# A change to a kernel

A Trainium2 kernel in Tile for eight cores. Each change is traced through the code before it is run; then its result is given, and at the end why.

## The reference

~~~python
import jax, jax.numpy as jnp
from jax import lax
import numpy as np
D_MODEL = 1024
BATCH = 1
SEQ = 512
DEPTH = 2
N_MIXERS = 2
CHUNK = 64
RMS_EPS = 1e-6
RWKV_HEAD = 64
RWKV_HEADS = D_MODEL // RWKV_HEAD
DECAY_LORA = max(32, int(round(1.8 * D_MODEL ** 0.5 / 32)) * 32)
A_LORA = max(32, int(round(1.8 * D_MODEL ** 0.5 / 32)) * 32)
GATE_LORA = max(32, int(round(0.6 * D_MODEL ** 0.8 / 32)) * 32)
GN_EPS = 64e-5
N_SHIFT_MIX = 6
SGU_BLOCK = 128
D_SGU = D_MODEL
SGU_GROUPS = 8
SGU_GROUP_DIM = D_SGU // SGU_GROUPS
LN_EPS = 1e-5
D_FF = -(-8 * D_MODEL // (3 * 256)) * 256
N_A = (DEPTH + 1) // N_MIXERS + (0 if N_MIXERS == 2 else 0)
N_B = DEPTH // N_MIXERS
kernel_name = "rwkv7_sgu_interleaved_sandwich_trunk"
def _rmsnorm(x, g):
    x32 = x.astype(jnp.float32)
    y = x32 * lax.rsqrt(jnp.mean(x32 * x32, axis=-1, keepdims=True) + RMS_EPS)
    return (y * g.astype(jnp.float32)).astype(x.dtype)
def _token_shift(x):
    return jnp.pad(x[:, :-1], ((0, 0), (1, 0), (0, 0)))
def _rwkv7_scan(r, w, k, v, a, b):
    B, T, H, N = r.shape
    def step(S, inp):
        r_t, w_t, k_t, v_t, a_t, b_t = inp
        sa = jnp.einsum('bhij,bhj->bhi', S, a_t)
        S = (S * w_t[:, :, None, :]
             + sa[..., None] * b_t[:, :, None, :]
             + v_t[..., None] * k_t[:, :, None, :])
        y = jnp.einsum('bhij,bhj->bhi', S, r_t)
        return S, y
    xs = tuple(jnp.moveaxis(t, 1, 0) for t in (r, w, k, v, a, b))
    S0 = jnp.zeros((B, H, N, N), jnp.float32)
    _, y = lax.scan(step, S0, xs)
    return jnp.moveaxis(y, 0, 1)
def _rwkv7_time_mix(x, mix, w_rkv, w0, w1, w2, a0, a1, a2, g1, g2,
                    k_k, k_a, r_k, gn_w, gn_b, w_o):
    B, T, D = x.shape
    H, N = RWKV_HEADS, RWKV_HEAD
    f32 = jnp.float32
    xx = _token_shift(x) - x
    xs = x[None] + xx[None] * mix[:, None, None, :]
    r, k, v = jnp.einsum('cbtd,cde->cbte', xs[:3], w_rkv)
    xw, xa, xg = xs[3], xs[4], xs[5]
    w_raw = (w0 + jnp.tanh(xw @ w1) @ w2).astype(f32)
    w_log = -jax.nn.softplus(-w_raw) - 0.5
    decay = jnp.exp(-jnp.exp(w_log))
    a = jax.nn.sigmoid(a0 + (xa @ a1) @ a2)
    g = jax.nn.sigmoid(xg @ g1) @ g2
    heads = lambda t: t.reshape(B, T, H, N).astype(f32)
    kk = heads(k * k_k)
    kk = kk / jnp.maximum(jnp.sqrt(jnp.sum(kk * kk, axis=-1, keepdims=True)), 1e-12)
    k = k * (1.0 + (a - 1.0) * k_a)
    r_h, k_h, v_h, a_h = heads(r), heads(k), heads(v), heads(a)
    y = _rwkv7_scan(r_h, decay.reshape(B, T, H, N), k_h, v_h, -kk, kk * a_h)
    mu = jnp.mean(y, axis=-1, keepdims=True)
    var = jnp.mean(jnp.square(y - mu), axis=-1, keepdims=True)
    y = (y - mu) * lax.rsqrt(var + GN_EPS)
    y = y * gn_w.reshape(H, N).astype(f32) + gn_b.reshape(H, N).astype(f32)
    y = y + jnp.sum(r_h * k_h * r_k.astype(f32), axis=-1, keepdims=True) * v_h
    y = y.reshape(B, T, D).astype(x.dtype)
    return (y * g) @ w_o
def _sgu_mixer(x, w_in, b_in, ln_w, ln_b, ws, bs, w_out):
    B, T, D = x.shape
    h = jax.nn.gelu(x @ w_in + b_in, approximate=False)
    u, v = jnp.split(h, 2, axis=-1)
    v32 = v.astype(jnp.float32)
    mu = jnp.mean(v32, axis=-1, keepdims=True)
    var = jnp.mean(jnp.square(v32 - mu), axis=-1, keepdims=True)
    v = ((v32 - mu) * lax.rsqrt(var + LN_EPS) * ln_w.astype(jnp.float32)
         + ln_b.astype(jnp.float32)).astype(x.dtype)
    n_blk = T // SGU_BLOCK
    vb = v.reshape(B, n_blk, SGU_BLOCK, SGU_GROUPS, SGU_GROUP_DIM)
    chunk_id = jnp.arange(SGU_BLOCK) // CHUNK
    mask = chunk_id[None, :] <= chunk_id[:, None]
    ws_m = jnp.where(mask[None], ws, jnp.zeros((), ws.dtype))
    s = jnp.einsum('gij,bnjgc->bnigc', ws_m, vb) + bs.T[None, None, :, :, None]
    s = s.reshape(B, T, D_SGU)
    return (u * s) @ w_out
def _swiglu(x, w_gate, w_up, w_down):
    return (jax.nn.silu(x @ w_gate) * (x @ w_up)) @ w_down
def setup_float32(seed: int = 0) -> dict:
    key = jax.random.key(0)
    ks = jax.random.split(key, 32)
    D = D_MODEL
    nrm = lambda k, shape, scale: jax.random.normal(k, shape, jnp.float32) * scale
    return {
        "x": nrm(ks[0], (BATCH, SEQ, D), 1.0),
        "norm_gains": 1.0 + nrm(ks[1], (DEPTH, 4, D), 0.1),
        "rwkv_mix": jax.random.uniform(ks[2], (N_A, N_SHIFT_MIX, D), jnp.float32),
        "rwkv_w_rkv": nrm(ks[3], (N_A, 3, D, D), D ** -0.5),
        "rwkv_w0": jax.random.uniform(ks[4], (N_A, D), jnp.float32, -6.5, -1.5),
        "rwkv_w1": nrm(ks[5], (N_A, D, DECAY_LORA), D ** -0.5),
        "rwkv_w2": nrm(ks[6], (N_A, DECAY_LORA, D), 0.5 * DECAY_LORA ** -0.5),
        "rwkv_a0": nrm(ks[7], (N_A, D), 0.1),
        "rwkv_a1": nrm(ks[8], (N_A, D, A_LORA), D ** -0.5),
        "rwkv_a2": nrm(ks[9], (N_A, A_LORA, D), 0.5 * A_LORA ** -0.5),
        "rwkv_g1": nrm(ks[10], (N_A, D, GATE_LORA), D ** -0.5),
        "rwkv_g2": nrm(ks[11], (N_A, GATE_LORA, D), GATE_LORA ** -0.5),
        "rwkv_k_k": 0.85 + nrm(ks[12], (N_A, D), 0.05),
        "rwkv_k_a": 1.0 + nrm(ks[13], (N_A, D), 0.05),
        "rwkv_r_k": -0.04 + nrm(ks[14], (N_A, RWKV_HEADS, RWKV_HEAD), 0.02),
        "rwkv_gn_w": 1.0 + nrm(ks[15], (N_A, D), 0.1),
        "rwkv_gn_b": nrm(ks[16], (N_A, D), 0.02),
        "rwkv_w_o": nrm(ks[17], (N_A, D, D), D ** -0.5),
        "sgu_w_in": nrm(ks[18], (N_B, D, 2 * D_SGU), D ** -0.5),
        "sgu_b_in": nrm(ks[19], (N_B, 2 * D_SGU), 0.02),
        "sgu_ln_w": 1.0 + nrm(ks[20], (N_B, D_SGU), 0.1),
        "sgu_ln_b": nrm(ks[21], (N_B, D_SGU), 0.02),
        "sgu_ws": nrm(ks[22], (N_B, SGU_GROUPS, SGU_BLOCK, SGU_BLOCK), SGU_BLOCK ** -0.5),
        "sgu_bs": 1.0 + nrm(ks[23], (N_B, SGU_GROUPS, SGU_BLOCK), 0.1),
        "sgu_w_out": nrm(ks[24], (N_B, D_SGU, D), D_SGU ** -0.5),
        "ffn_w_gate": nrm(ks[25], (DEPTH, D, D_FF), D ** -0.5),
        "ffn_w_up": nrm(ks[26], (DEPTH, D, D_FF), D ** -0.5),
        "ffn_w_down": nrm(ks[27], (DEPTH, D_FF, D), D_FF ** -0.5),
    }
def reference_float32(x, norm_gains,
              rwkv_mix, rwkv_w_rkv, rwkv_w0, rwkv_w1, rwkv_w2, rwkv_a0, rwkv_a1, rwkv_a2,
              rwkv_g1, rwkv_g2, rwkv_k_k, rwkv_k_a, rwkv_r_k, rwkv_gn_w, rwkv_gn_b, rwkv_w_o,
              sgu_w_in, sgu_b_in, sgu_ln_w, sgu_ln_b, sgu_ws, sgu_bs, sgu_w_out,
              ffn_w_gate, ffn_w_up, ffn_w_down):
    for i in range(DEPTH):
        j = i // N_MIXERS
        h = _rmsnorm(x, norm_gains[i, 0])
        if i % N_MIXERS == 0:
            h = _rwkv7_time_mix(h, rwkv_mix[j], rwkv_w_rkv[j], rwkv_w0[j], rwkv_w1[j],
                                rwkv_w2[j], rwkv_a0[j], rwkv_a1[j], rwkv_a2[j], rwkv_g1[j],
                                rwkv_g2[j], rwkv_k_k[j], rwkv_k_a[j], rwkv_r_k[j],
                                rwkv_gn_w[j], rwkv_gn_b[j], rwkv_w_o[j])
        else:
            h = _sgu_mixer(h, sgu_w_in[j], sgu_b_in[j], sgu_ln_w[j], sgu_ln_b[j],
                           sgu_ws[j], sgu_bs[j], sgu_w_out[j])
        x = x + _rmsnorm(h, norm_gains[i, 1])
        h = _rmsnorm(x, norm_gains[i, 2])
        h = _swiglu(h, ffn_w_gate[i], ffn_w_up[i], ffn_w_down[i])
        x = x + _rmsnorm(h, norm_gains[i, 3])
    return x
_drawn_inputs = setup_float32
def setup_float32(seed=0):
    import zlib
    import numpy as np
    out = dict(_drawn_inputs(seed))
    spreads = {}
    factors = {'rwkv_w1': 3.001,
     'rwkv_w2': 2.974,
     'rwkv_gn_b': 2.967,
     'sgu_b_in': 4.129,
     'sgu_ln_b': 7.808}
    for name, (base, spread) in spreads.items():
        noise = np.random.default_rng([zlib.crc32(name.encode()), seed]).standard_normal(out[name].shape)
        drawn = base * np.exp(spread * noise) if base else spread * noise
        out[name] = __import__('jax').numpy.asarray(drawn.astype(out[name].dtype))
    for name, factor in factors.items():
        out[name] = (out[name] * factor).astype(out[name].dtype)
    return out
def setup_inputs():
    return {k: jnp.asarray(v).astype(jnp.bfloat16) for k, v in setup_float32(0).items()}
def reference(**inputs):
    out = reference_float32(**{k: v.astype(jnp.float32) for k, v in inputs.items()})
    return jax.tree.map(lambda v: v.astype(jnp.bfloat16), out)
~~~

## The kernel

This version passes the check below. Parts that the changes do not touch are left out, as marked.

~~~python
import math
import ml_dtypes
import numpy as np
from concourse import mybir
import concourse.bass as bass
F32 = mybir.dt.float32
BF = mybir.dt.bfloat16
AF = mybir.ActivationFunctionType
OP = mybir.AluOpType
ALL = ("core_a", "core_b", "hbm")
GROUPS = [list(range(8))]
def input_shard_spec():
    return {
# ... lines 14 to 25 left out
        "sgu_ln_w": (None, ALL),
# ... lines 27 to 33 left out
def kernel(tc, ins, outs):
    nc = tc.nc
    out = outs[0]
    V, S, PE, PL, SP = nc.vector, nc.scalar, nc.tensor, nc.gpsimd, nc.sync
    LAM = math.exp(-0.5)
    from contextlib import ExitStack
    with tc.sbuf_pool(name="sb", bufs=1) as pool, tc.psum_pool(name="ps", bufs=8) as pp, ExitStack() as es:
# ... lines 41 to 43 left out
        def sb(shape, dt=BF, name=None, tag=None):
            cnt[0] += 1
            name = name or f"t{cnt[0]}"
            return cur[0].tile(shape, dt, name=name, tag=tag or name)
        def keep(shape, dt=BF, name=None):
            return pool.tile(shape, dt, name=name)
        def ps(shape=(128, 512), dt=F32):
            cnt[0] += 1
            return pp.tile(list(shape), dt, name=f"ps{cnt[0]}", tag="ps")
        LNE, EXT, SIL, GEL = "natural_log_exp_and_others", "exp_and_others", "silu_and_others", "gelu_and_others"
        SETOF = {AF.Ln: (LNE,), AF.Exp: (LNE, EXT), AF.Tanh: (EXT,), AF.Silu: (SIL,), AF.Gelu: (GEL,)}
        tstate = {"set": None, "last": None, "pre": None}
        def nosync(a, b, why):
            tc.add_manual_dep(a.ins, b.ins.name, mybir.DependencyInfo(mybir.DependencyClass.NoSync, mybir.DependencyReason.DATA), reason=why)
        def table(name):
            p_ = S.preload_act_table_set(name)
            for q_ in tstate["last"] or []:
                nosync(p_, q_, "table order")
            tstate.update(set=name, last=[p_], pre=p_)
        def act(o, i, f, **kw):
            if f in SETOF and tstate["set"] not in SETOF[f]:
                table(SETOF[f][0])
            r_ = S.activation(o, i, f, **kw)
            if f in SETOF:
                nosync(r_, tstate["pre"], "table set")
                tstate["last"].append(r_)
            return r_
        sched = {mybir.EngineType.PE, mybir.EngineType.Activation, mybir.EngineType.DVE, mybir.EngineType.Pool}
        with tc.manual_schedule(engines=sched):
            ones = keep([128, 128], name="ones")
            V.memset(ones[:], 1.0)
            ident = keep([128, 128], name="ident")
            PL.affine_select(ident[:], ones[:], pattern=[[1, 128]], compare_op=OP.is_equal, fill=0.0, base=0, channel_multiplier=-1)
# ... lines 77 to 79 left out
            SP.dma_start(x_sb[:], ins["x"][0])
            rows = sb([14, 1024], name="rows")
            S.dma_start(rows[0:8, :], ins["norm_gains"].rearrange("i n d -> (i n) d"))
            SP.dma_start(rows[8:14, :], ins["rwkv_mix"][0])
# ... lines 84 to 86 left out
            S.dma_start(wl1[:], ins["rwkv_w1"][0].rearrange("(p k) e -> p k e", p=128))
            table(LNE)
            SP.dma_start(al1[:], ins["rwkv_a1"][0].rearrange("(p k) e -> p k e", p=128))
            SP.dma_start(gl1[:], ins["rwkv_g1"][0].rearrange("(p k) e -> p k e", p=128))
            wr = sb([128, 24, 128], name="wr")
            def load_wr(c):
                SP.dma_start(wr[:, c * 8:c * 8 + 8, :], ins["rwkv_w_rkv"][0, c].rearrange("(p k) e -> p k e", p=128))
# ... lines 94 to 96 left out
            for i, n in enumerate(["rwkv_w0", "rwkv_a0", "rwkv_k_k", "rwkv_k_a"]):
                SP.dma_start(vrow[i:i + 1, 0, :], ins[n][:, :])
            lvm = sb([128, 12, 64], name="lvm")
            wa2 = sb([128, 128], name="wa2")
            eps6 = keep([128, 1], F32, name="eps6")
# ... lines 102 to 115 left out
            zer = keep([128, 128], name="zer")
# ... lines 117 to 122 left out
            V.scalar_tensor_tensor(cen[:], blk[:], -1.0 / 64, ident[:], OP.mult, OP.add)
# ... lines 124 to 128 left out
            epsl = keep([128, 1], F32, name="epsl")
            V.memset(epsl[:], 1e-5)
# ... lines 131 to 143 left out
            SP.dma_start(lvm[:].rearrange("p a b -> p (a b)"), tabd[:])
            load_wr(0)
            SP.dma_start(wa2[0:64, :], ins["rwkv_w2"][0])
            SP.dma_start(wa2[64:128, :], ins["rwkv_a2"][0])
            id64 = lvm[:, 9, :]
            pid_s = SP.partition_id()
            g2 = sb([128, 2, 128], name="g2")
            def warm(n):
                pz_ = ps()
                for _ in range(n):
                    PE.matmul(pz_[:], lhsT=ones[:], rhs=wz[:], start=True, stop=True)
            warm(3)
# ... lines 156 to 161 left out
            def rstd_of(sq):
                pm = ps([128, 64])
                for k in range(8):
                    PE.matmul(pm[:], lhsT=ones[:], rhs=sq[:, k * 64:(k + 1) * 64], start=(k == 0), stop=(k == 7))
                ln = sb([128, 64], F32)
                act(ln[:], pm[:], AF.Ln, bias=eps6[:], scale=1.0 / 1024)
                rs = sb([128, 64], F32)
                act(rs[:], ln[:], AF.Exp, scale=-0.5)
                return rs[:].unsqueeze(1).to_broadcast([128, 8, 64])
            def prenorm(xT, i, n):
                sq = square_of(xT[:])
                xg = sb([128, 8, 64], F32)
                V.tensor_tensor(xg[:], v3(xT[:]), gain(i, n), OP.mult)
# ... lines 175 to 178 left out
            def postnorm(z, xT, i, n):
# ... lines 180 to 186 left out
                V.tensor_tensor(xn[:], t[:].rearrange("p k t -> p (k t)"), xT[:], OP.add)
                return xn
            def gather(dst, dst_all, src, pat):
                with tc.collective(replica_groups=GROUPS, shared_outs=[dst_all], sems=1) as cc:
                    (recv,) = cc.sems
                    inc = cc.remote_dma_broadcast_einops(dst, src, remote_sem=recv, repeat=pat)
                    cc.wait_inc(recv, inc, acquire=[dst_all])
# ... lines 194 to 198 left out
            px = [ps([128, 4, 64], BF) for _ in range(2)]
# ... lines 200 to 204 left out
            cols = keep([128, 8, 14], F32, name="cols")
            V.tensor_copy(cols[:], pc[:])
            def gain(i, n):
                return cols[:, :, i * 4 + n].unsqueeze(2).to_broadcast([128, 8, 64])
            def colb(m, n):
                return cols[:, :, 8 + m].unsqueeze(2).to_broadcast([128, 8, n])
# ... lines 211 to 231 left out
            table(EXT)
            for f in HF:
                V.tensor_tensor(dh[:, f, 0:65], hp[:, f, 0:65], hp[:, f, 1:66], OP.subtract)
            xT = keep([128, 512], F32, name="xT0")
# ... lines 236 to 241 left out
            def xs_of(eng, m):
                eng.tensor_tensor(xs[m][:], dh[:, :, 0:65], mixB[m][:, :, 0:65], OP.mult)
                eng.tensor_tensor(xs[m][:], xs[m][:], hp[:, :, 1:66], OP.add)
# ... lines 245 to 247 left out
            for f in range(2):
                V.tensor_tensor(xs1[f][:], xs1[f][:], hp[:, HF[f], 1:66], OP.add)
            V.tensor_tensor(dg5[:], dh[:, :, 0:65], mixB[5][:, :, 0:65], OP.mult)
            pl = [ps([128, 65]) for _ in range(3)]
# ... lines 252 to 257 left out
            vc = keep([128, 2, 16], F32, name="vc")
# ... lines 259 to 262 left out
            pk = [ps([128, 256]) for _ in range(2)]
# ... lines 264 to 268 left out
            with tc.collective(replica_groups=GROUPS, shared_outs=[xa1[0][:], xa1[1][:], lg[:], xa[0][:], lq[:], xa[2][:]], sems=6) as cc:
# ... lines 270 to 273 left out
                for f in range(2):
                    send(xa1[f][:], xs1[f][:], f, "R p k t -> S p k R t")
                V.tensor_tensor(xs[2][:], dh[:, :, 0:65], mixB[2][:, :, 0:65], OP.mult)
                V.tensor_tensor(xs[2][:], xs[2][:], hp[:, :, 1:66], OP.add)
                act(lh[:], pl[0][:], AF.Copy)
                send(lg[:], lh[:], 2, "R p t -> S p R t")
                PL.dma_start(wr[:, 16:24, :], ins["rwkv_w_rkv"][0, 2].rearrange("(p k) e -> p k e", p=128))
                SP.dma_start(g2[:, 0, :], ins["rwkv_g2"][0, 0:128, :])
                SP.dma_start(g2[0:32, 1, :], ins["rwkv_g2"][0, 128:160, :])
                for i, n in enumerate(["rwkv_gn_w", "rwkv_gn_b", "sgu_ln_w", "sgu_ln_b"]):
                    SP.dma_start(vrow[i:i + 1, 1, :], ins[n][:, :])
                SP.dma_start(vrow[4:5, 1, :], ins["rwkv_r_k"].rearrange("o h n -> o (h n)"))
                burow = keep([1, 128], name="burow")
                SP.dma_start(burow[:], ins["sgu_b_in"][:, bass.ds(pid_s * 128, 128)])
                act(vc[:, 0], vp[:], AF.Copy)
                act(lp[0:32, 1, :], pl[2][0:32, :], AF.Copy)
                gate_lora(1, 128, 0)
                act(lp[:, 0, :], pl[1][:], AF.Copy)
                send(xa[0][:], xs[0][:], 3, "R p k t -> S p k R t")
                send(lq[:], lp[:], 4, "R p c t -> S p c R t")
                send(xa[2][:], xs[2][:], 5, "R p k t -> S p k R t")
                for s_, inc, dst in pend:
                    cc.wait_inc(s_, inc, acquire=[dst])
            V.tensor_tensor(xa1[0][:, :, 1:8, 0], xa1[0][:, :, 1:8, 0], xa1[0][:, :, 0:7, 64], OP.add)
            for f in range(2):
                V.tensor_copy(v3(xT[:])[:, 4 * f:4 * f + 4], px[f][:])
            w0, a0, k_k, k_a = [vc[:, 0, i:i + 1] for i in range(4)]
            gn_w, gn_b, ln_w, ln_b, r_k = [vc[:, 1, i:i + 1] for i in range(5)]
# ... lines 302 to 310 left out
            V.tensor_scalar(oka[:], k_a, -0.5, 1.0, OP.mult, OP.add)
            V.tensor_tensor(xa1[1][:, :, 1:8, 0], xa1[1][:, :, 1:8, 0], xa1[1][:, :, 0:7, 64], OP.add)
            def m3(m):
                return m.unsqueeze(1).to_broadcast([128, 4, 64])
            HR = [slice(0, 64), slice(64, 128)]
            G2 = range(2)
            def fix(eng, t):
                eng.tensor_tensor(t[:, :, 1:8, 0], t[:, :, 1:8, 0], t[:, :, 0:7, 64], OP.add)
# ... lines 319 to 326 left out
            kkr, ksq, rnx, prn = ([None] * 2 for _ in range(4))
            en, kk, aen, ka, kb, kp, Kt, rt, pr, pv, vt = ([None] * 2 for _ in range(11))
            BI = [sb([128, 4, 2, 64], name=f"BI{g}") for g in G2]
            Bt = [BI[g][:, :, 0, :] for g in G2]
            for g in G2:
                PL.tensor_copy(BI[g][:, :, 1, :], id64.unsqueeze(1).to_broadcast([128, 4, 64]))
# ... lines 333 to 337 left out
            def pairs(dst, lhs, rhs, start=True):
                for c in range(4):
                    for r in HR:
                        PE.matmul(dst[r, c, :], lhsT=lhs(r, c), rhs=rhs(r, c), start=start, stop=True, skip_group_check=not start)
            for f, g in ((0, 0), (0, 1), (1, 0)):
                k_proj(f, g)
            V.tensor_tensor(lg[:, 1:8, 0], lg[:, 1:8, 0], lg[:, 0:7, 64], OP.add)
# ... lines 345 to 352 left out
            def th_w(g):
                act(sg[g][:], pwa[0][:, g * 256:g * 256 + 256], AF.Tanh, bias=w0h[:], scale=0.5)
            def th_a(g):
                act(ag[g][:], pwa[1][:, g * 256:g * 256 + 256], AF.Tanh, bias=a0h[:], scale=0.5)
            def kb_of(g):
                kb[g] = sb([128, 256])
                act(kb[g][:], pk[g][:], AF.Copy)
# ... lines 360 to 372 left out
            def spread(g):
                rnx[g] = sb([128, 2, 2, 64])
                V.tensor_copy(rnx[g][:], r4[g][:].unsqueeze(3).to_broadcast([128, 2, 2, 64]))
# ... lines 376 to 379 left out
            def decay_a(g):
                V.tensor_scalar(sg[g][:], sg[g][:], 1.0, None, OP.add)
            def decay_b(g):
                V.tensor_tensor_scan(cs[g][:], cmask[:], sg[g][:], 0.0, OP.mult, OP.add)
            X, XT, LT, pX, pXT, pLT, pL, pz, Z = ([None] * 2 for _ in range(9))
# ... lines 385 to 393 left out
            def exps(g):
                en[g] = sb([128, 256])
                act(en[g][:], cs[g][:], AF.Exp, scale=LAM / 2)
                act(ep[g][:, :, 1:65], v3(cs[g][:]), AF.Exp, scale=-LAM / 2)
# ... lines 398 to 400 left out
            def ab(g):
                aen[g] = sb([128, 256])
                V.scalar_tensor_tensor(aen[g][:], ag[g][:], 1.0, en[g][:], OP.add, OP.mult)
                V.tensor_tensor(Bt[g], v3(kk[g][:]), v3(aen[g][:]), OP.mult)
                V.tensor_tensor(At[g], v3(kk[g][:]), ep[g][:, :, 0:64], OP.mult)
            def kcopy(g):
                ka[g] = sb([128, 256])
                act(ka[g][:], ag[g][:], AF.Identity, scale=hka[:], bias=oka[:])
# ... lines 409 to 419 left out
            def init(g, mid=None):
# ... lines 421 to 428 left out
                V.tensor_tensor(X[g], X[g], m3(id64), OP.add)
            def zero(t):
                PE.matmul(t[:], lhsT=zer[:], rhs=cmask[:], start=True, stop=True, skip_group_check=True)
            def full(dst, lhs, rhs, start=False):
                PE.matmul(dst[:], lhsT=lhs, rhs=rhs, start=start, stop=True, skip_group_check=True)
# ... lines 434 to 436 left out
            def load_xt(g):
                full(pXT[g], ident[:], XT[g])
                XT[g] = sb([128, 4, 64], name=f"XTi_{g}")[:]
                act(XT[g], pXT[g][:], AF.Copy)
# ... lines 441 to 446 left out
            def z_mask(g, li):
                Z[g] = sb([128, 4, 64], name=f"Z{li}_{g}")
                V.tensor_tensor(Z[g][:], pz[g][:], m3(lvm[:, li, :]), OP.mult)
            def x_up(g, li):
                pairs(pX[g], lambda r, c: XT[g][r, c, :], lambda r, c: Z[g][r, c, :], start=False)
                X[g] = sb([128, 4, 64], name=f"X{li}_{g}")[:]
                act(X[g], pX[g][:], AF.Copy)
            def xt_up(g, li):
                XTo = XT[g]
                pairs(pXT[g], lambda r, c: Z[g][r, c, :], lambda r, c: XTo[r, c, :], start=False)
                XT[g] = sb([128, 4, 64], name=f"XT{li}_{g}")[:]
                act(XT[g], pXT[g][:], AF.Copy)
# ... lines 459 to 463 left out
            def evac(dst, lhs, rhs, mask=None, scale=None, defer=True):
                pt = ps([128, 4, 64])
                pairs(pt, lhs, rhs)
                if scale is not None:
                    act(dst, pt[:], AF.Copy, scale=scale)
# ... lines 469 to 479 left out
            def f_dg(g):
                PL.tensor_tensor(dg[g], ep[g][:, :, 64:65].to_broadcast([128, 4, 64]), m3(id64), OP.mult)
# ... lines 482 to 485 left out
            def f_vb(g):
# ... lines 487 to 489 left out
                act(f2(vt[g][:]), pv[g][:], AF.Copy)
# ... lines 491 to 496 left out
            def f_ra(g):
                act(RA[g], pL[g][:, :, 1, :], AF.Copy, scale=-1.0)
            def f_mq(g):
                pt = wide(Kt[g], ARD[g][:, :, 0:2])
                late.append(lambda: V.tensor_tensor(MQ[g][:], pt[:], lvm[:, 7:9, :].unsqueeze(1).to_broadcast([128, 4, 2, 64]), OP.mult))
            def f_pb(g):
                pt = wide(Bt[g], ARD[g][:, :, 1:3])
                act(BD[g], pt[:, :, 1, :], AF.Copy, scale=0.5)
# ... lines 505 to 507 left out
            def f_kd(g):
                evac(KD[g][:], lambda r, c: Kt[g][r, c, :], lambda r, c: dg[g][r, c, :], scale=1.0)
            def f_ru(g):
                evac(RU[g], lambda r, c: MT[g][r, c, :], lambda r, c: VV[g][r, c, :], scale=1.0)
# ... lines 512 to 515 left out
            def f_gg():
                act(gg[:], pg[0][:], AF.Copy, scale=0.5)
# ... lines 518 to 521 left out
            def gb_of(g):
                o = slice(g * 256, g * 256 + 256)
                late.append(lambda: V.tensor_tensor(gb[:, o], pb[g][:], f2(vt[g][:]), OP.mult))
                late.append(lambda: PL.tensor_scalar(gb[:, o], gb[:, o], gn_b, None, OP.add))
# ... lines 526 to 528 left out
            def late_cols(g):
                vp = ps([128, 16], BF)
                PE.transpose(vp[:], vrow[:, 1, :], ident[0:16, 0:16])
                act(vc[:, 1], vp[:], AF.Copy)
            def v_of(g, f):
# ... lines 534 to 536 left out
                if f == 1:
                    vt[g] = sb([128, 4, 64])
                    act(f2(vt[g][:]), pv[g][:], AF.Copy)
            ob = ones[:, 0:64].unsqueeze(1).to_broadcast([128, 8, 64])
# ... lines 541 to 565 left out
            pr = [ps([128, 256]) for _ in range(2)]
# ... lines 567 to 583 left out
            act(rt[0][:], pr[0][:], AF.Copy)
            act(gh[:, 0], lq[:, 0, :, 0:64], AF.Tanh, scale=0.5)
            act(gh[0:32, 1], lq[0:32, 1, :, 0:64], AF.Tanh, scale=0.5)
# ... lines 587 to 591 left out
            act(rt[1][:], pr[1][:], AF.Copy)
# ... lines 593 to 610 left out
            acc = dict(start=False, skip_group_check=True)
            def s_local(g):
                n = 4 - g
                pS[g] = ps([128, n, 64])
                PE.matmul(pS[g][:], lhsT=zer[:], rhs=cmask[:, 0:64 * n], start=True, stop=True, skip_group_check=True)
# ... lines 616 to 618 left out
            def half(g, li, fs, zm=True):
# ... lines 620 to 625 left out
                for f, *q in fs:
# ... lines 627 to 656 left out
            def wu(g):
                for f in range(2):
# ... lines 659 to 664 left out
                    else:
                        act(WU[g][:, 2:4], pt[:], AF.Copy)
# ... lines 667 to 673 left out
            def pg_add(g, f):
                fs = slice(2 * f, 2 * f + 2)
                V.tensor_tensor(PG[g][:, fs], pPG[g][:, fs], ARD[g][:, fs, 1:3], OP.add)
# ... lines 677 to 681 left out
            def y_zero(q):
                n = YG[q][1]
                pY[q] = ps([128, n, 64])
                PE.matmul(pY[q][:], lhsT=zer[:], rhs=wz[:, 0:64 * n], start=True, stop=True, skip_group_check=True)
# ... lines 686 to 699 left out
            ysq, pvar, lnv = [None] * 2, [None] * 2, [None] * 2
# ... lines 701 to 712 left out
            def norm_ln(q):
                n = YG[q][1]
                lnv[q] = sb([128, n * 64], F32)
                act(lnv[q][:], pvar[q][:], AF.Ln, bias=epsg[:], scale=1.0 / 64)
            def norm_ex(q):
                n = YG[q][1]
                rsv[q] = sb([128, n * 64])
                act(rsv[q][:], lnv[q][:], AF.Exp, scale=-0.5)
            def norm_b(q):
# ... lines 722 to 724 left out
                V.tensor_tensor(y4[:, o], yt[q][:], gb[:, o], OP.add)
# ... lines 726 to 733 left out
            table(LNE)
            bdu(0)
            st_copy(0)
            pg_mm(0)
            pg_add(0, 0)
            flush()
            s_local(1)
            y_zero(0)
            y_zero(1)
            s_step(0)
            st_copy(1)
            pg_add(0, 1)
            bdu(1)
            pg_mm(1)
            y_local(0)
            s_step(1)
            st_copy(2)
            pg_add(1, 0)
            y_local(1)
            y_local(2)
            s_step(2)
            st_copy(3)
            pg_add(1, 1)
            gb_mm(1)
            gb_of(1)
            y_local(3)
            y_step(0)
            s_step(3)
            st_copy(4)
            flush()
            gb_gate(0)
            gb_gate(1)
            y_local(4)
            y_local(5)
            y_step(1)
            y_step(2)
            s_step(4)
            st_copy(5)
            y_step(3)
            norm_sq(0, 0)
            y_local(6)
            y_step(4)
            s_step(5)
            norm_sq(0, 1)
            norm_ln(0)
            y_local(7)
            st_copy(6)
            y_step(5)
            y_step(6)
            norm_sq(1, 0)
            norm_y(0)
            norm_ex(0)
            norm_sq(1, 1)
            norm_y(1)
            norm_ln(1)
            norm_ex(1)
            norm_b(0)
            norm_b(1)
            yg = keep([128, 8, 64], name="yg")
            a2a(yg[:], y4[:], "R p (S t) -> S p R t")
        wo = keep([128, 8, 1024], name="wo")
        wov = ins["rwkv_w_o"][0].rearrange("(k p) e -> p k e", p=128)
        wout = keep([128, 8, 1024], name="wout")
        woutv = ins["sgu_w_out"][0].rearrange("(k p) e -> p k e", p=128)
        wgt, wup, wdn = [keep([128, 8, 352], name="wg0")], [keep([128, 8, 352], name="wu0")], [keep([128, 3, 1024], name="wd0")]
        wiu = keep([128, 8, 128], name="wiu")
        wiv = keep([128, 8, 128], name="wiv")
        bv = keep([1, 128], name="bv")
# ... lines 802 to 807 stand in the diff
                for q in range(2):
                    SP.dma_start(wt[i][:, 4 * q:4 * q + 4, :], src[:, 4 * q:4 * q + 4, :])
            d = ins["ffn_w_down"][i]
            SP.dma_start(wdn[i][:, 0:2, :], d[0:256, :].rearrange("(k p) e -> p k e", p=128))
            SP.dma_start(wdn[i][0:96, 2, :], d[256:352, :])
        with tc.manual_schedule(engines={mybir.EngineType.SP}):
            PL.tensor_copy(wo[0:1, 0, 0:1], lg[0:1, 0, 0:1])
            for q in range(4):
                SP.dma_start(wo[:, 2 * q:2 * q + 2, :], wov[:, 2 * q:2 * q + 2, :])
            load_ffn(0)
# ... lines 818 to 823 stand in the diff
            SP.dma_start(wiv[:], wiw[:, :, bass.ds(pid_s * 128 + 1024, 128)])
            for q in range(4):
                SP.dma_start(wout[:, 2 * q:2 * q + 2, :], woutv[:, 2 * q:2 * q + 2, :])
        phase.close()
        cur[0] = es.enter_context(tc.sbuf_pool(name="phB", bufs=1, reuse_waits="tile"))
        wgt.append(sb([128, 8, 352], name="wg1"))
        wup.append(sb([128, 8, 352], name="wu1"))
        wdn.append(sb([128, 3, 1024], name="wd1"))
        wz2 = sb([128, 512], name="wz2")
        def warm(n):
            p_ = ps()
            for _ in range(n):
                PE.matmul(p_[:], lhsT=ones[:], rhs=wz2[:], start=True, stop=True)
        def bc(ap, n=4):
            return ap.unsqueeze(1).to_broadcast([128, n, 64])
        def halves(t):
            return [t[:, 0:4], t[:, 4:8]]
        def prep(xT, i, n, i2, n2):
            gg = sb([128, 8], F32, tag="gg")
            V.tensor_tensor(gg[:], cols[:, :, i * 4 + n], cols[:, :, i2 * 4 + n2], OP.mult)
            gq = sb([128, 8], F32, tag="gq")
            V.tensor_tensor(gq[:], cols[:, :, i * 4 + n], cols[:, :, i * 4 + n], OP.mult)
            G2 = sb([128, 8, 128], tag="G2")
            PL.tensor_copy(G2[:], gq[:].unsqueeze(2).to_broadcast([128, 8, 128]))
            sqx = sb([128, 512], tag="sqx")
            act(sqx[:], xT[:], AF.Square)
            xgp = sb([128, 8, 64], F32, tag="xgp")
            V.tensor_tensor(xgp[:], v3(xT[:]), gain(i, n), OP.mult)
            xg2 = sb([128, 8, 64], F32, tag="xg2")
            V.tensor_tensor(xg2[:], v3(xT[:]), gain(i2, n2), OP.mult)
            sx = sb([128, 64], F32, tag="sx")
            return gg, G2, xgp, xg2, sx, sqx
        def prep_sum(P):
            pm = ps([128, 64])
            for k in range(8):
                PE.matmul(pm[:], lhsT=ones[:], rhs=P[5][:, k * 64:(k + 1) * 64], start=(k == 0), stop=(k == 7))
            V.tensor_copy(P[4][:], pm[:])
        def rsqrt_of(s, square=False):
            ln = sb([128, 64], F32)
            act(ln[:], s[:], AF.Ln, bias=eps6[:], scale=1.0 / 1024)
            rs = sb([128, 64], F32)
            act(rs[:], ln[:], AF.Exp, scale=-0.5)
            if not square:
                return rs
            rq = sb([128, 64], F32)
            act(rq[:], ln[:], AF.Exp, scale=-1.0)
            return rs, rq
        KP = ((0, 2), (2, 2), (4, 4))
        def residual_h(z, P):
            gg, G2, xgp, xg2, sx, _ = P
            sq, zx, zq = sb([128, 8, 64], tag="sq"), sb([128, 8, 64], tag="zx"), sb([128, 8, 64], F32, tag="zq")
            pa, pb, pc_ = ps([128, 64]), ps([128, 64]), ps([128, 64])
            for f in range(2):
                act(halves(sq)[f], z[f][:], AF.Square)
                V.tensor_tensor(halves(zx)[f], z[f][:], halves(xgp)[f], OP.mult)
                V.tensor_tensor(halves(zq)[f], z[f][:], gg[:, 4 * f:4 * f + 4].unsqueeze(2).to_broadcast([128, 4, 64]), OP.mult)
            for f in range(2):
                for k in range(4 * f, 4 * f + 4):
                    PE.matmul(pa[:], lhsT=ones[:], rhs=sq[:, k, :], start=(k == 0), stop=(k == 7))
            for f in range(2):
                for k in range(4 * f, 4 * f + 4):
                    PE.matmul(pb[:], lhsT=G2[:, k, :], rhs=sq[:, k, :], start=(k == 0), stop=(k == 7))
                for k in range(4 * f, 4 * f + 4):
                    PE.matmul(pc_[:], lhsT=ones[:], rhs=zx[:, k, :], start=(k == 0), stop=(k == 7))
            rs, rq = rsqrt_of(pa, square=True)
# ... lines 889 to 891 left out
            V.tensor_tensor(s1[:], s1[:], sx[:], OP.add)
            V.tensor_tensor(s2[:], s1[:], s2[:], OP.add)
            V.tensor_scalar(s2[:], s2[:], 0.0, None, OP.max)
            rs2 = rsqrt_of(s2)
            for f, eng in ((1, PL), (0, V)):
                eng.tensor_tensor(halves(zq)[f], halves(zq)[f], bc(rs[:]), OP.mult)
                eng.tensor_tensor(halves(zq)[f], halves(zq)[f], halves(xg2)[f], OP.add)
            h = [sb([128, nk, 64], tag=f"h{q}") for q, (_, nk) in enumerate(KP)]
            for q, (k0, nk) in enumerate(KP):
                V.tensor_tensor(h[q][:], zq[:, k0:k0 + nk, :], bc(rs2[:], nk), OP.mult)
            return h, rs
        def residual_x(z, rs, xT, i, n):
# ... lines 904 to 908 left out
            PL.tensor_tensor(xn[:], t[:].rearrange("p k t -> p (k t)"), xT[:], OP.add)
            return xn
        def gather2(h, nm):
            hx = [sb([128, nk, 512], name=f"{nm}{q}", tag=f"{nm[:2]}{q}") for q, (_, nk) in enumerate(KP)]
            with tc.collective(replica_groups=GROUPS, shared_outs=[t[:] for t in hx], sems=len(KP)) as cc:
                inc = [cc.remote_dma_broadcast_einops(hx[q][:], h[q][:], remote_sem=cc.sems[q], repeat="R p k t -> S p k (R t)")
                       for q in range(len(KP))]
                for q in range(len(KP)):
                    cc.wait_inc(cc.sems[q], inc[q], acquire=[hx[q][:]])
            return [hx[q][:, k, :] for q, (_, nk) in enumerate(KP) for k in range(nk)]
        def out_proj(w, src):
            z = [ps([128, 4, 64]) for _ in range(2)]
# ... lines 921 to 925 left out
        def ffn_up(i, hx, P=None, hook=None):
            acts = []
            pgu = {}
            def mm(m, j, ks):
                o, n = MT_[m]
                for k in ks:
                    PE.matmul(pgu[m, j][0:n, :], lhsT=(wgt, wup)[j][i][:, k, o:o + n], rhs=hx[k], start=(k == 0), stop=(k == 7))
# ... lines 933 to 944 left out
            for k0, nk in KP[:-1]:
                for m in range(2):
                    for j in range(2):
                        mm(m, j, range(k0, k0 + nk))
            k0, nk = KP[-1]
            for m in range(2):
                for j in range(2):
                    mm(m, j, range(k0, k0 + nk))
                if m == 0 and P is not None:
                    prep_sum(P)
                glu(m)
            for j in range(2):
                pgu[2, j] = ps()
                mm(2, j, range(8))
            glu(2)
            return acts
        PIECES = ((0, 4), (4, 2), (6, 2))
        def ffn_down(i, acts):
            part = [sb([128, nd, 512], name=f"part{i}_{q}", tag=f"part{q}") for q, (_, nd) in enumerate(PIECES)]
            rec = [sb([128, 8, nd, 64], name=f"rec{i}_{q}", tag=f"rec{q}") for q, (_, nd) in enumerate(PIECES)]
            table(LNE)
            with tc.collective(replica_groups=GROUPS, shared_outs=[t[:] for t in rec], sems=3) as cc:
                pd = {}
                def mm(d, ms):
                    for m in ms:
                        ac, n = acts[m]
                        PE.matmul(pd[d][:], lhsT=wdn[i][0:n, m, d::8], rhs=ac[0:n, :], start=(m == 0), stop=(m == 2))
                inc = []
                for d in (0, 1):
                    pd[d] = ps()
                    mm(d, (0, 1))
                for q, (d0, nd) in enumerate(PIECES):
                    for d in range(d0, d0 + nd):
                        if d < 2:
                            mm(d, (2,))
                        else:
                            pd[d] = ps()
                            mm(d, (0, 1, 2))
                        if d % 2 == 0 or d == 1:
                            V.tensor_copy(part[q][:, d - d0, :], pd[d][:])
                        else:
                            act(part[q][:, d - d0, :], pd[d][:], AF.Copy)
                    inc.append(cc.remote_dma_broadcast_einops(rec[q][:], part[q][:], remote_sem=cc.sems[q], rearrange="R p d (S t) -> S p R d t"))
                for q in range(3):
                    cc.wait_inc(cc.sems[q], inc[q], acquire=[rec[q][:]])
            z = [ps([128, 4, 64]) for _ in range(2)]
            for q, (d0, nd) in enumerate(PIECES):
                for r in range(8):
                    PE.matmul(z[d0 // 4][:, d0 % 4:d0 % 4 + nd, :], lhsT=ident[:], rhs=rec[q][:, r], start=(r == 0), stop=(r == 7))
            return z
        with tc.manual_schedule(engines=sched):
            V.memset(wz2[:], 0.0)
            P = prep(xT, 0, 1, 0, 2)
            prep_sum(P)
            warm(2)
            z = out_proj(wo, yg)
            h, rs = residual_h(z, P)
            table(SIL)
            hx = gather2(h, "hf0")
            xT = residual_x(z, rs, xT, 0, 1)
            for t in (wgt[1], wup[1]):
                for q in (0, 4):
                    PL.tensor_copy(t[0:1, q, 0:1], h[0][0:1, 0, 0:1])
            for q in (0, 2):
                PL.tensor_copy(wdn[1][0:1, q, 0:1], h[0][0:1, 0, 0:1])
            load_ffn(1)
            warm(13)
            P = prep(xT, 0, 3, 1, 0)
# ... lines 1013 to 1019 stand in the diff
                    PE.transpose(p[:], burow[:], ident[0:1, 0:1])
                    V.tensor_copy(bu[:], p[:])
                    p = ps([128, 128], BF)
                    PE.transpose(p[:], ws_sb[:], ident[:])
                    V.tensor_copy(wsT[:], p[:])
                    V.memset(wsT[64:128, 0:64], 0.0)
                elif m == 1:
                    p = ps([1, 128])
                    PE.matmul(p[:], lhsT=ones[:, 0:1], rhs=wsT[:], start=True, stop=True)
# ... lines 1029 to 1037 stand in the diff
            table(GEL)
# ... lines 1039 to 1090 stand in the diff
            h, rs = residual_h(z, P)
            table(SIL)
            hx = gather2(h, "hf1")
            xT = residual_x(z, rs, xT, 1, 1)
            warm(13)
            acts = ffn_up(1, hx)
            z = ffn_down(1, acts)
            sq, zg = sb([128, 8, 64], tag="sq"), sb([128, 8, 64], F32, tag="zq")
            pa = ps([128, 64])
            for f in range(2):
                act(halves(sq)[f], z[f][:], AF.Square)
                V.tensor_tensor(halves(zg)[f], z[f][:], gain(1, 3)[:, 4 * f:4 * f + 4], OP.mult)
                for k in range(4 * f, 4 * f + 4):
                    PE.matmul(pa[:], lhsT=ones[:], rhs=sq[:, k, :], start=(k == 0), stop=(k == 7))
            rs = rsqrt_of(pa)
            xb = sb([128, 8, 64], name="xb")
            xv = v3(xT[:])
            for f, eng in ((1, PL), (0, V)):
                eng.tensor_tensor(halves(zg)[f], halves(zg)[f], bc(rs[:]), OP.mult)
                eng.tensor_tensor(halves(xb)[f], halves(zg)[f], xv[:, 4 * f:4 * f + 4], OP.add)
            po = [ps([64, 4, 128], BF) for _ in range(2)]
            for k in range(8):
                PE.transpose(po[k // 4][:, k % 4, :], xb[:, k, :], ident[:])
            xo = [sb([64, 512], name=f"xo{q}") for q in range(2)]
            for q in range(2):
                xov = xo[q][:].rearrange("t (p k) -> t k p", k=8)
                V.tensor_copy(xov[:, 0:4], po[0][:, :, q * 64:q * 64 + 64])
                act(xov[:, 4:8], po[1][:, :, q * 64:q * 64 + 64], AF.Copy)
            og = [sb([64, 8, 512], name=f"og{q}") for q in range(2)]
            with tc.collective(replica_groups=GROUPS, shared_outs=[t[:] for t in og], sems=2) as cc:
                inc = [cc.remote_dma_broadcast_einops(og[q][:], xo[q][:], remote_sem=cc.sems[q], repeat="R p f -> S p R f") for q in range(2)]
                for q in range(2):
                    cc.wait_inc(cc.sems[q], inc[q], acquire=[og[q][:]])
            ov = out[0].rearrange("(r t) d -> t r d", t=64)
            SP.dma_start(ov[:, :, 0:512], og[0][:])
            S.dma_start(ov[:, :, 512:1024], og[1][:])
~~~

## The check

Each version is built for the chip and then run in the instruction-level simulator with its race detector on. The run must end, and the outputs must be finite and agree with the reference within bounds. A version can fail by a data race, a semaphore race, a deadlock, NaN or inf, wrong values, a read of memory that it has not written, or a refusal by the build. The simulator fills memory that was never written with NaN and refuses most reads of bytes that still belong to an earlier tile. Tile gives a tile its slot at its first write; tiles of one tag take their slots in the order in which the code first writes them, while other ready work may be reordered; a deadlock over slots is found when the kernel is built. The race detector takes semaphore waits and drains, with what follows from them, as order. Queue order serves between TensorE's matmuls and transposes, except in the row-tile case below; on another engine it does not order a compute instruction's write after an earlier compute instruction's read, whatever the distance. It also counts as data races, when nothing orders them, two engines on one PSUM bank and 32-partition quadrant, reads included; two matmuls from different row tiles of one tiling mode into one bank and quadrant; and two Pool instructions in which different Q7 cores both read or both write the same 16 partitions, the cores being counted from each operand's start partition. A wait on an engine's compute instruction covers its earlier compute instructions. Most reads of SBUF or PSUM bytes last written under another tensor's name are refused, padding included.

## Change 1, to the kernel above

~~~diff
--- before.py
+++ after.py
@@ -802,6 +802,7 @@
         ws_sb = keep([128, 128], name="ws_sb")
         bs_sb = keep([1, 128], name="bs_sb")
         lbrow = keep([1, 128], name="lbrow")
+        lwrow = keep([1, 128], name="lwrow")
         def load_ffn(i):
             for wt, nm in ((wgt, "ffn_w_gate"), (wup, "ffn_w_up")):
                 src = ins[nm][i].rearrange("(p k) e -> p k e", p=128)
@@ -818,6 +819,7 @@
             SP.dma_start(ws_sb[:], ins["sgu_ws"][0, 0])
             SP.dma_start(bs_sb[:], ins["sgu_bs"][0])
             SP.dma_start(lbrow[:], ins["sgu_ln_b"][:, :])
+            SP.dma_start(lwrow[:], ins["sgu_ln_w"][:, :])
             SP.dma_start(bv[:], ins["sgu_b_in"][:, bass.ds(pid_s * 128 + 1024, 128)])
             wiw = ins["sgu_w_in"][0].rearrange("(p k) e -> p k e", p=128)
             SP.dma_start(wiu[:], wiw[:, :, bass.ds(pid_s * 128, 128)])
@@ -1013,7 +1015,7 @@
             bu = sb([128, 1], F32, name="bu")
             wsT = sb([128, 128], name="wsT")
             rsrow = sb([1, 128], name="rsrow")
-            T2 = sb([128, 128], F32, name="T2")
+            LW = sb([128, 128], F32, name="LW")
             def sgu_consts(m):
                 if m == 0:
                     p = ps([128, 1], BF)
@@ -1029,9 +1031,8 @@
                     V.tensor_copy(rsrow[:], p[:])
                 else:
                     p = ps([128, 128])
-                    PE.matmul(p[:], lhsT=lbrow[:], rhs=rsrow[:], start=True, stop=False)
-                    PE.matmul(p[:], lhsT=ones[0:1, :], rhs=bs_sb[:], start=False, stop=True)
-                    V.tensor_copy(T2[:], p[:])
+                    PE.matmul(p[:], lhsT=ones[0:1, :], rhs=lwrow[:], start=True, stop=True)
+                    V.tensor_copy(LW[:], p[:])
             acts = ffn_up(0, hx, P, sgu_consts)
             z = ffn_down(0, acts)
             h, rs = residual_h(z, P)
@@ -1039,52 +1040,66 @@
             hx = gather2(h, "hs")
             xT = residual_x(z, rs, xT, 0, 3)
             warm(9)
-            P = prep(xT, 1, 1, 1, 2)
             vg = sb([128, 4, 128], F32, name="vg")
             st = sb([128, 2, 4], F32, name="st")
             pu_ = ps()
             pvt = [ps([128, 128]) for _ in range(4)]
             for t in range(4):
                 PE.matmul(pvt[t][:], lhsT=ones[0:1, :], rhs=bv[:], start=True, stop=False)
-            for k0, nk in KP:
+            def umm(k0, nk):
                 for k in range(k0, k0 + nk):
                     PE.matmul(pu_[:], lhsT=wiu[:, k, :], rhs=hx[k], start=(k == 0), stop=(k == 7))
+            def vmm(t, k0, nk):
+                for k in range(k0, k0 + nk):
+                    PE.matmul(pvt[t][:], lhsT=hx[k][:, t * 128:(t + 1) * 128], rhs=wiv[:, k, :], start=False, stop=(k == 7))
+            for k0, nk in KP[:-1]:
+                umm(k0, nk)
                 for t in range(4):
-                    for k in range(k0, k0 + nk):
-                        PE.matmul(pvt[t][:], lhsT=hx[k][:, t * 128:(t + 1) * 128], rhs=wiv[:, k, :], start=False, stop=(k == 7))
-            prep_sum(P)
+                    vmm(t, k0, nk)
+            for t in range(4):
+                vmm(t, *KP[-1])
+                act(vg[:, t, :], pvt[t][:], AF.Gelu, accum_out=st[:, 0, t:t + 1])
+                jk = sb([128, 128], F32, name=f"jk{t}")
+                V.scalar_tensor_tensor(jk[:], vg[:, t, :], 1.0, vg[:, t, :], OP.mult, OP.mult, accum_out=st[:, 1, t:t + 1])
+            umm(*KP[-1])
+            stg = sb([128, 8, 8], F32, name="stg")
+            gather(stg[:], stg[:], st[:].rearrange("p a t -> p (a t)"), "R p e -> S p R e")
             ug = sb([128, 512], name="ug")
             act(ug[:], pu_[:], AF.Gelu, bias=bu[:])
-            for t in range(4):
-                act(vg[:, t, :], pvt[t][:], AF.Gelu, accum_out=st[:, 0, t:t + 1])
-                jk = sb([128, 128], F32, tag="jk")
-                V.scalar_tensor_tensor(jk[:], vg[:, t, :], 1.0, vg[:, t, :], OP.mult, OP.mult, accum_out=st[:, 1, t:t + 1])
             table(LNE)
-            stg = sb([128, 8, 8], F32, name="stg")
-            gather(stg[:], stg[:], st[:].rearrange("p a t -> p (a t)"), "R p e -> S p R e")
+            P = prep(xT, 1, 1, 1, 2)
+            prep_sum(P)
+            psg = [ps([128, 2, 128]) for _ in range(2)]
+            def twice(r):
+                return r.unsqueeze(1).to_broadcast([1, 2, 128])
+            for f in range(2):
+                PE.matmul(psg[f][:], lhsT=lbrow[:], rhs=twice(rsrow[:]), start=True, stop=False)
+                PE.matmul(psg[f][:], lhsT=ones[0:1, :], rhs=twice(bs_sb[:]), start=False, stop=True)
             sm = sb([128, 8], F32)
             V.tensor_reduce(sm[:], stg[:].rearrange("p r e -> p e r"), mybir.AxisListType.X, OP.add)
-            V.tensor_scalar(sm[:], sm[:], 1.0 / 1024, None, OP.mult)
-            mu = sm[:, 0:4]
-            var = sb([128, 4], F32)
-            V.tensor_tensor(var[:], mu, mu, OP.mult)
-            V.tensor_tensor(var[:], sm[:, 4:8], var[:], OP.subtract)
+            var, m2, mu = sb([128, 4], F32), sb([128, 4], F32), sb([128, 4], F32)
+            V.scalar_tensor_tensor(m2[:], sm[:, 0:4], -1.0 / 1024, sm[:, 0:4], OP.mult, OP.mult)
+            V.tensor_scalar(mu[:], sm[:, 0:4], 1.0 / 1024, None, OP.mult)
+            V.tensor_tensor(var[:], sm[:, 4:8], m2[:], OP.add)
             V.tensor_scalar(var[:], var[:], 0.0, None, OP.max)
-            act(var[:], var[:], AF.Ln, bias=epsl[:])
-            rsl = sb([128, 4], F32)
-            act(rsl[:], var[:], AF.Exp, scale=-0.5)
-            vn = sb([128, 4, 128], name="vn")
-            psg = [ps([128, 2, 128]) for _ in range(2)]
-            sgt = sb([128, 4, 128], F32, name="sgt")
+            lnv, rsl = sb([128, 4], F32), sb([128, 4], F32)
+            act(lnv[:], var[:], AF.Ln, bias=epsl[:], scale=1.0 / 1024)
+            act(rsl[:], lnv[:], AF.Exp, scale=-0.5)
+            vn = [sb([128, 128], name=f"vn{t}") for t in range(4)]
+            wst = [sb([128, 128], name=f"wst{t}") for t in range(4)]
             us = sb([128, 4, 128], name="us")
             for t in range(4):
-                V.tensor_scalar(vn[:, t, :], vg[:, t, :], sm[:, t:t + 1], rsl[:, t:t + 1], OP.subtract, OP.mult)
-                PE.matmul(psg[t // 2][:, t % 2, :], lhsT=vn[:, t, :], rhs=wsT[:], start=True, stop=True)
+                V.scalar_tensor_tensor(vn[t][:], vg[:, t, :], mu[:, t:t + 1], LW[:], OP.subtract, OP.mult)
+            for t in range(4):
+                if t < 2:
+                    act(wst[t][:], wsT[:], AF.Copy, scale=rsl[:, t:t + 1])
+                else:
+                    V.tensor_scalar(wst[t][:], wsT[:], rsl[:, t:t + 1], None, OP.mult)
+            for t in range(4):
+                PE.matmul(psg[t // 2][:, t % 2, :], lhsT=vn[t][:], rhs=wst[t][:], start=False, stop=True, skip_group_check=True)
             for f in range(2):
                 fs = slice(2 * f, 2 * f + 2)
-                V.scalar_tensor_tensor(sgt[:, fs], psg[f][:], ln_w, T2[:].unsqueeze(1).to_broadcast([128, 2, 128]), OP.mult, OP.add)
-                V.tensor_tensor(us[:, fs], sgt[:, fs], ug[:].rearrange("p (a b) -> p a b", b=128)[:, fs], OP.mult)
-            warm(5)
+                V.tensor_tensor(us[:, fs], psg[f][:], ug[:].rearrange("p (a b) -> p a b", b=128)[:, fs], OP.mult)
             ug2 = sb([128, 8, 64], name="ug2")
             a2a(ug2[:], us[:].rearrange("p a b -> p (a b)"), "R p (S t) -> S p R t")
             z = out_proj(wout, ug2)
~~~

### Trace

**Step 1. Inventory in diff order.**
- A new persistent tile `lwrow` [1,128] bf16 is created, with one SP DMA from `sgu_ln_w`.
- `T2` becomes `LW`, same shape and dtype.
- The last arm of `sgu_consts` does one K=1 matmul of ones by `lwrow` instead of two matmuls with `lbrow` and `bs_sb`.
- In the mixer, `prep`/`prep_sum` move behind the gather. The last K piece is split so that v tiles come first. `jk` becomes four tiles. The gather moves ahead of the `ug` Gelu and `table(LNE)`.
- `psg` is seeded by K=1 matmuls and accumulated into later. `vn` and `wst` become four tiles each, `sgt` goes, and `var`, `m2`, `mu`, `lnv`, `rsl` are recast.
- `warm(5)` goes.

**Step 2. `lwrow`: who writes it, and is the shape right?** The spec `"sgu_ln_w": (None, ALL)` shards the last axis over eight cores, so `ins["sgu_ln_w"][:, :]` is [1,128]. The existing vrow loop also puts it into a one-row slot. The DMA fills all 256 bytes of the row. `lwrow` comes from `keep`, so `phase.close()` does not recycle it. Its reader is the matmul in the hook, and Tile orders that after the DMA.

**Step 3. `LW`.** `PE.matmul(p[:], lhsT=ones[0:1, :], rhs=lwrow[:], start=True, stop=True)` gives out[j,d] = 1·lw[d], 128×128. `V.tensor_copy(LW[:], p[:])` evacuates it as fp32. The rows are tokens and the columns channels, matching `vg[:, t, :]`, whose matmul has tokens as output partitions. Both operands are bf16 on partition 0.

**Step 4. Do the constants formerly folded into `T2` still arrive?** `psg[f]` starts with lb[d]·rs[i] over [2,128], then adds bs[i]. `rsrow` is written at m==1 of the hook, before this read; `lbrow` and `bs_sb` are persistent and loaded by SP. `unsqueeze(1).to_broadcast([1,2,128])` gives 256 moving columns with a zero middle step, within 512. So each half t receives the old `T2` content.

**Step 5. Accumulation bits in `psg`.** Does the later slice matmul add or overwrite? The first seed, `start=True`, covers columns 0..255 on 128 partitions and sets their bits. The second adds. For t=0, `start=False` on columns 0..127 adds, and t=1 adds on 128..255; t=2 and 3 do so in the other bank. No later `start=True` hits these banks, since each `ps` tile is padded to a bank. The Trainium skill's PSUM page says a matmul without `first_mm` accumulates where the bit is set. The reopened group carries `skip_group_check=True`.

**Step 6. Row tiles.** K=1 at partition 0 and K=128 write one bank. The check's race names two different row tiles of one mode. K=1 sits in row tile 0, and the K=128 matmul takes the whole array, so they are not two row tiles of one mode; the two seeds share tile 0. TensorE queue order covers them.

**Step 7. PSUM slots.** First writes on PE: pvt0..pvt3 (bias), `pu_`, `pm`, psg0, psg1: eight tiles for eight slots. Earlier tiles are z, pa, pb, pc_ of `residual_h` and the warm tile. Their consumers precede this section in the DVE and ACT code, except that the lines of `residual_x` are left out; it is called earlier. Does `pm` wait on something behind it? It needs `sqx` from ACT Square, which follows the `ug` Gelu, which needs `umm(*KP[-1])`, issued before `pm`. No cycle. The seeds need no gather result. After them, `out_proj` needs two slots, and pvt and `pu_` are released by ACT Gelus already issued.

**Step 8. Matmul split.** Pieces (0,2) and (2,2): `umm`, then four `vmm`. Last piece (4,4): t=0..3 with `stop` at k=7, then `umm` k=4..7. Each pvt sees k=0..7 once after its bias, and `pu_` starts at k=0. ACT reads pvt[0] while PE writes pvt[1], in another bank.

**Step 9. Statistics and gather.** `st[:,0,t]` by ACT and `st[:,1,t]` by DVE fill all eight columns before the send; `stg` receives eight cores × eight columns. Now `prep` follows the gather. Its Pool copy to `G2` may queue behind the collective, but the send reads only `st`, whose producers precede it. Every core issues the collectives in this same order. No cycle.

**Step 10. Tags of `prep`.** `gg`, `G2`, `xgp`, `xg2`, `sx`, `sqx` are re-written after the previous `P` was consumed by `residual_h`, called earlier. `xT` is Pool's output from `residual_x`, also earlier.

**Step 11. Tables.** All five Gelus precede `table(LNE)` in code, and `nosync` ties the load behind them. Ln and Exp follow. Square and Copy are outside `SETOF`; the skill's ScalarE page lists copy as present in every set, and of Square it does not say so. `P[5]` was also Squared under other sets before.

**Step 12. Arithmetic.** m2 = −s²/1024, var = Σv² − s²/1024, floored at 0; Ln(var/1024 + 1e-5), Exp(−0.5·) gives rsl. mu = s/1024. vn = (v−mu)·lw. wst[j,i] = wsT[j,i]·rsl[j], a per-token scale on the contracted partition, right for block t. The product sums j, giving s[d,i]; the seed lb·rs is rightly not scaled. The result equals the old normalisation, with bf16 rounding of similar relative size.

**Step 13. Operand legality.** `act(..., AF.Copy, scale=rsl[:, t:t+1])` uses a [128,1] pointer scale; the skill's ScalarE page allows scale as a pointer operand. Whether the builder treats Copy specially is not printed; `kcopy` uses Identity, though with a pointer bias too. The DVE scalars are fp32 [128,1]. The final `tensor_tensor` reads one PSUM input and one SBUF input, and writes bf16 to SBUF.

**Step 14. Ordering and space.** `us[:, fs]` reads `psg[f]` after its two matmuls; at f=0 PE may still write the other bank. Growth per partition: lwrow 256, jk +1536, wst +1024, sgt −2048, small tiles about 100. The total cannot be formed, but growth is under 1 KiB. The removed `warm(5)` carried no data.

**Step 15. Weighing.** No race, cycle or unwritten read emerged. The riskiest new access is the add into the seeded `psg`, closed by the `start=True` seed covering all 256 columns. The pointer scale on Copy remains the residual build risk. The expected result is a pass.

Verdict before the run: it passes the check (chance of passing: 87 in 100).

### Result

The version passed the check.

## Why change 1 passed

A near version gave wrong values:

~~~text
AssertionError: relative error 3.302961e-01 > 2e-2
assert 0.3302960654983367 < 0.02
~~~

From that version to this one:

~~~diff
--- before.py
+++ after.py
@@ -1071,7 +1071,9 @@
             prep_sum(P)
             psg = [ps([128, 2, 128]) for _ in range(2)]
-            for t in range(4):
-                PE.matmul(psg[t // 2][:, t % 2, :], lhsT=lbrow[:], rhs=rsrow[:], start=True, stop=False, skip_group_check=True)
-                PE.matmul(psg[t // 2][:, t % 2, :], lhsT=ones[0:1, :], rhs=bs_sb[:], start=False, stop=False, skip_group_check=True)
+            def twice(r):
+                return r.unsqueeze(1).to_broadcast([1, 2, 128])
+            for f in range(2):
+                PE.matmul(psg[f][:], lhsT=lbrow[:], rhs=twice(rsrow[:]), start=True, stop=False)
+                PE.matmul(psg[f][:], lhsT=ones[0:1, :], rhs=twice(bs_sb[:]), start=False, stop=True)
             sm = sb([128, 8], F32)
             V.tensor_reduce(sm[:], stg[:].rearrange("p r e -> p e r"), mybir.AxisListType.X, OP.add)
~~~

The weakest place is the two pre-seeded `psg` banks: bias terms go in first and the four `vn`/`wst` products, two per bank, are added much later with `start=False`. It holds because each bank is cleared exactly once. `PE.matmul(psg[f][:], lhsT=lbrow[:], rhs=twice(rsrow[:]), start=True, stop=False)` covers all 256 columns, the `bs_sb` matmul adds, and no later `start=True` touches that bank before `us` is read.

The near version seeded by `t`, so `psg[t // 2]` received two `start=True` matmuls. The seed for t=1 cleared the bits of the whole 2 KiB bank, the t=0 columns included; t=3 did the same to t=2. Data stayed, but the later `start=False` product for t=0 and t=2 found clear bits and overwrote the seed, losing lb·rs + bs. For t=1 and t=3 the bits were still set, so those added correctly. Half the token blocks therefore lost their bias, which agrees with the finite error `3.302961e-01 > 2e-2`; the message names no line, but the differing lines are only these seeds.

The rule is the skill's PSUM page: a first matmul clears bits over the bank by the quadrants written, not just its own columns. `skip_group_check=True` on the near version's seeds did not change it.

The trace in hindsight. Step 5 decided it: one `start=True` over columns 0..255 per bank, then adds, and "no later `start=True` hits these banks".

Step 7's slot count holds on the printed lines: four `pvt`, `pu_`, `pm` and two `psg` make eight, and `pm` waits only on work issued before it.

Step 7 leans on the unprinted lines of `residual_x`, and step 13 left open a pointer scale on `AF.Copy`, a guess about the builder. The pass settles that build doubt and the slot order; it says nothing of the chip.

To carry over. When several column slices of one PSUM bank are seeded and added to later, check that only the first matmul into that bank and quadrants has `start=True`, or that one seed covers every slice; a second start makes the earlier slices' later adds overwrite.
